# A change to a kernel

A Trainium2 kernel in Tile. Each change is traced through the code before it is run; then its result is given, and at the end why.

## The inputs

From the reference program:

~~~python
D_MODEL = 2048
BATCH = 1
SEQ = 512
DEPTH = 1
HEAD_DIM = 128
ATTN_WIDTH = D_MODEL // 2
ATTN_HEADS = ATTN_WIDTH // HEAD_DIM
POOL_WIDTH = D_MODEL // 2
POOL_WINDOWS = (2, 4, 8, 16)
POOL_GROUPS = len(POOL_WINDOWS)
POOL_GROUP_WIDTH = POOL_WIDTH // POOL_GROUPS
DILATED_PATTERNS = ((128, 1), (512, 4), (2048, 16))
SUB_BLOCK = 128
D_FF = 4 * D_MODEL
ROPE_THETA = 10000.0
LN_EPS = 1e-5
DEEPNORM_ALPHA = (2.0 * DEPTH) ** 0.25
DEEPNORM_BETA = (8.0 * DEPTH) ** -0.25
IN_SPLITS = (ATTN_WIDTH, 2 * ATTN_WIDTH, 3 * ATTN_WIDTH, 3 * ATTN_WIDTH + POOL_WIDTH,
             3 * ATTN_WIDTH + POOL_WIDTH + D_MODEL)
IN_WIDTH = 3 * ATTN_WIDTH + POOL_WIDTH + 2 * D_MODEL
kernel_name = "dilated_attn_pool_gated_hybrid_deepnorm"
_drawn_inputs = setup_inputs
def setup_inputs(seed: int = 0) -> dict:
    key = jax.random.key(seed)
    ks = jax.random.split(key, 20)
    f32 = jnp.float32
    def nrm(k, shape, fan_in, gain=1.0):
        return jax.random.normal(k, shape, f32) * (gain * fan_in ** -0.5)
    x = jax.random.normal(ks[0], (BATCH, SEQ, D_MODEL), f32)
    positions = (jnp.arange(SEQ, dtype=jnp.int32)[None, :]
                 + jax.random.randint(ks[1], (BATCH, 1), 0, 1024, dtype=jnp.int32))
    w_in = jnp.concatenate([
        nrm(ks[2], (DEPTH, D_MODEL, 2 * ATTN_WIDTH), D_MODEL),
        nrm(ks[3], (DEPTH, D_MODEL, ATTN_WIDTH), D_MODEL, DEEPNORM_BETA),
        nrm(ks[4], (DEPTH, D_MODEL, POOL_WIDTH), D_MODEL),
        nrm(ks[5], (DEPTH, D_MODEL, 2 * D_MODEL), D_MODEL),
    ], axis=-1)
    w_pool = nrm(ks[6], (DEPTH, POOL_GROUPS, POOL_GROUP_WIDTH, POOL_GROUP_WIDTH), POOL_GROUP_WIDTH)
    pool_scale = 1.0 + 0.1 * jax.random.normal(ks[7], (DEPTH, POOL_WIDTH), f32)
    w_branch_attn = nrm(ks[8], (DEPTH, ATTN_WIDTH, D_MODEL), ATTN_WIDTH, DEEPNORM_BETA)
    w_branch_pool = nrm(ks[9], (DEPTH, POOL_WIDTH, D_MODEL), POOL_WIDTH, DEEPNORM_BETA)
    w_out = nrm(ks[10], (DEPTH, D_MODEL, D_MODEL), D_MODEL, DEEPNORM_BETA)
    ln_mix_g = 1.0 + 0.05 * jax.random.normal(ks[11], (DEPTH, D_MODEL), f32)
    ln_mix_b = 0.02 * jax.random.normal(ks[12], (DEPTH, D_MODEL), f32)
    w_ff1 = nrm(ks[13], (DEPTH, D_MODEL, D_FF), D_MODEL, DEEPNORM_BETA)
    w_ff2 = nrm(ks[14], (DEPTH, D_FF, D_MODEL), D_FF, DEEPNORM_BETA)
    ln_ff_g = 1.0 + 0.05 * jax.random.normal(ks[15], (DEPTH, D_MODEL), f32)
    ln_ff_b = 0.02 * jax.random.normal(ks[16], (DEPTH, D_MODEL), f32)
    return {"x": x, "positions": positions, "w_in": w_in, "w_pool": w_pool,
            "pool_scale": pool_scale, "w_branch_attn": w_branch_attn,
            "w_branch_pool": w_branch_pool, "w_out": w_out, "ln_mix_g": ln_mix_g,
            "ln_mix_b": ln_mix_b, "w_ff1": w_ff1, "w_ff2": w_ff2,
            "ln_ff_g": ln_ff_g, "ln_ff_b": ln_ff_b}
def setup_inputs(seed=0):
    import zlib
    import numpy as np
    out = dict(_drawn_inputs(seed))
    spreads = {}
    factors = {'pool_scale': 4.09, 'w_branch_attn': 3.165, 'ln_mix_b': 2.89, 'ln_ff_b': 2.902}
    for name, (base, spread) in spreads.items():
        noise = np.random.default_rng([zlib.crc32(name.encode()), seed]).standard_normal(out[name].shape)
        drawn = base * np.exp(spread * noise) if base else spread * noise
        out[name] = __import__('jax').numpy.asarray(drawn.astype(out[name].dtype))
    for name, factor in factors.items():
        out[name] = (out[name] * factor).astype(out[name].dtype)
    return out
~~~

## The kernel

This version passes the check below.

~~~python
from contextlib import ExitStack
import numpy as np
import concourse.bass as bass
import concourse.tile as tile
from concourse import mybir
from concourse._compat import with_exitstack
F32 = mybir.dt.float32
F32R = mybir.dt.float32r
I32 = mybir.dt.int32
AF = mybir.ActivationFunctionType
OP = mybir.AluOpType
PSUM = bass.MemoryType.PSUM
P = 128
S = 512
DM = 2048
HD = 128
NH = 8
AW = 1024
PW = 1024
DFF = 8192
WINDOWS = (2, 4, 8, 16)
PATTERNS = ((128, 1), (512, 4), (2048, 16))
THETA = 10000.0
EPS = 1e-5
ALPHA = 2.0 ** 0.25
SCALE = HD ** -0.5
NEG = -3.0e38
TWO_PI = 2.0 * np.pi
KK = 2
C_MADD, C_CNT, C_ID, C_RC, C_IF, C_W = 0, 512, 1024, 1152, 1216, 1217
def shape_constants():
    c = np.zeros((P, C_W), np.float32)
    q = np.arange(P)[:, None]
    for blk in range(4):
        dist = P * (3 - blk) + q - np.arange(P)[None, :]
        cnt = np.zeros((P, P), np.float32)
        for window, dilation in PATTERNS:
            cnt += (dist >= 0) & (dist % dilation == 0) & (dist <= window)
        c[:, C_CNT + blk * P:C_CNT + (blk + 1) * P] = cnt
        c[:, C_MADD + blk * P:C_MADD + (blk + 1) * P] = np.where(cnt > 0, 0.0, NEG)
    c[:, C_ID:C_ID + P] = np.eye(P)
    for g, w in enumerate(WINDOWS):
        c[:, C_RC + 16 * g:C_RC + 16 * g + 16] = 1.0 / np.minimum(np.arange(1, 17), w)
    half = HD // 2
    f = np.float64(THETA) ** (-np.arange(half, dtype=np.float64) / half)
    c[:, C_IF] = np.concatenate([f, f])
    return c
class Group:
    def __init__(self, w, nk, mode, act, evac, toks=(0, 4), side=()):
        self.w, self.nk, self.mode, self.act, self.evac = w, nk, mode, act, evac
        self.toks, self.side = toks, list(side)
        self.before = None
        self.ps = None
        self.order = (0, 1, 2, 3)
@with_exitstack
def decoder_layer(ctx: ExitStack, tc: tile.TileContext, x, positions, w_in, w_pool, pool_scale,
                  w_branch_attn, w_branch_pool, w_out, ln_mix_g, ln_mix_b, w_ff1, w_ff2,
                  ln_ff_g, ln_ff_b, consts, vectors, out, h_parts, h_rest, y_parts):
    nc = tc.nc
    G = ctx.enter_context(tc.tile_pool(name="G", bufs=1))
    PSs = ctx.enter_context(ExitStack())
    PS = PSs.enter_context(tc.tile_pool(name="PS", bufs=1, space=PSUM))
    ctx.enter_context(tc.manual_schedule())
    cst = G.tile([P, C_W], F32, name="cst")
    vec = G.tile([P, 40], F32, name="vec")
    psc, gcol, bcol = vec[:, :8], vec[:, 8:24], vec[:, 24:40]
    nh = G.tile([P, 1], F32, name="nh")
    stats = G.tile([P, 4, 4, 6], F32, name="stats")
    mv = G.tile([P, 4, 4], F32, name="mv")
    ident = cst[:, C_ID:C_ID + P]
    def split(dst_h, dst_l, src):
        nc.scalar.activation(dst_h, src, AF.Copy)
        nc.vector.tensor_tensor(dst_l, src, dst_h.bitcast(F32), op=OP.subtract)
    def act_tiles():
        return ([G.tile([P, 4, S], F32R, name="aH", bufs=4) for _ in range(4)],
                [G.tile([P, 4, S], F32R, name="aL", bufs=4) for _ in range(4)])
    groups, steps = [], []
    def add(*a, **k):
        g = Group(*a, **k)
        groups.append(g)
        return g
    raw, hi, lo = {}, {}, {}
    def load(i):
        if not isinstance(steps[i], tuple):
            return steps[i].load()
        g, k0 = steps[i]
        raw[i] = G.tile([P, KK, 512], F32, name="wr", bufs=3)
        nc.sync.dma_start(raw[i], g.w[k0 * P:(k0 + KK) * P, :].rearrange("(k p) n -> p k n", p=P))
    def split_w(i):
        if not isinstance(steps[i], tuple):
            return steps[i].split()
        hi[i] = G.tile([P, KK, 512], F32R, name="wh", bufs=3)
        lo[i] = G.tile([P, KK, 512], F32R, name="wl", bufs=3)
        split(hi[i], lo[i], raw.pop(i))
    def mult(i, mid):
        g, k0 = steps[i]
        t0, t1 = g.toks
        wh, wl = hi.pop(i), lo.pop(i)
        nb = 4 if g.mode == "ws" else t1 - t0
        if k0 == 0 and (g.mode == "ts" or t0 == 0):
            g.ps = [PS.tile([P, 512], F32, name="mm", bufs=6) for _ in range(nb)]
        for b in range(nb):
            if b == nb // 2:
                mid()
            for k in range(KK):
                ah, al = g.act(k0 + k)
                first, last = k0 + k == 0, k0 + k == g.nk - 1
                if g.mode == "ws":
                    c = slice(b * P, (b + 1) * P)
                    t = slice(t0 * P, t1 * P)
                    o = g.ps[b][:, t]
                    pairs = ((wh[:, k, c], ah[:, t]), (wh[:, k, c], al[:, t]), (wl[:, k, c], ah[:, t]))
                else:
                    t = slice((t0 + b) * P, (t0 + b + 1) * P)
                    o = g.ps[b]
                    pairs = ((ah[:, t], wh[:, k, :]), (ah[:, t], wl[:, k, :]), (al[:, t], wh[:, k, :]))
                for j, (l, r) in enumerate(pairs):
                    nc.tensor.matmul(o, l, r, start=first and j == 0, stop=last and j == 2)
    pos = [0, 0, 0]
    late = []
    def more():
        fill(pos[1] - 2)
    def fill(i):
        while pos[1] < min(i + 3, len(steps)):
            if pos[0] == pos[1]:
                load(pos[0])
                pos[0] += 1
            split_w(pos[1])
            pos[1] += 1
            while pos[0] < min(pos[1] + 3, len(steps)):
                load(pos[0])
                pos[0] += 1
    def emit(gs):
        for g in gs:
            n = g.nk // KK
            side = list(g.side)
            if g.before is not None:
                g.before()
            for s in range(n):
                i = pos[2]
                fill(i)
                take = -(-len(side) // (n - s))
                now, side = side[:take], side[take:]
                def mid():
                    if late:
                        late.pop(0)()
                    for f in now:
                        (f[0] if isinstance(f, tuple) else f)()
                mult(i, mid)
                pos[2] += 1
                if s == n - 1:
                    for b in g.order[:len(g.ps)]:
                        g.evac(b, g.ps[b])
                for f in now:
                    if isinstance(f, tuple):
                        f[1]()
    def cols(w, n0):
        return w[:, n0:n0 + 512]
    L1s = ExitStack()
    L1 = L1s.enter_context(tc.tile_pool(name="L1", bufs=1))
    xs = []
    for c in range(4):
        xs.append(L1.tile([P, 4, 512], F32, name="xs", tag=f"mg{c}"))
    xv = x.rearrange("(t p) d -> p t d", p=P)
    xH, xL = act_tiles()
    def x_load(c, q):
        nc.sync.dma_start(xs[c][:, :, q * 256:(q + 1) * 256], xv[:, :, c * 512 + q * 256:c * 512 + (q + 1) * 256])
    def x_t(k):
        p = PS.tile([P, S], F32, name="tp", bufs=1) if k % 2 else PS.tile([P, S], F32, name="sc", bufs=1)
        for t in range(4):
            nc.tensor.transpose(p[:, t * P:(t + 1) * P], xs[k // 4][:, t, (k % 4) * P:(k % 4 + 1) * P], ident)
        split(xH[k // 4][:, k % 4, :], xL[k // 4][:, k % 4, :], p)
    def xact(k):
        return xH[k // 4][:, k % 4, :], xL[k // 4][:, k % 4, :]
    ypH = [None] * 8
    ypL = [None] * 8
    mg = [None] * 4
    qT, kT, oH, oL = [None] * NH, [None] * NH, [None] * NH, [None] * NH
    vt = {}
    uu = {}
    def u_evac(n):
        def f(b, p):
            if b % 2 == 0:
                uu[2 * n + b // 2] = TA[0].tile([P, 2, S], F32, name="uu", bufs=2)
            nc.scalar.activation(uu[2 * n + b // 2][:, b % 2, :], p, AF.Copy)
        return f
    wp = {}
    def wpool_load():
        wp["r"] = L1.tile([P, 4, 2, 256], F32, name="wpr", tag="mg0")
        wp["h"] = L1.tile([P, 4, 2, 256], F32R, name="wph", tag="mg1")
        wp["l"] = L1.tile([P, 4, 2, 256], F32R, name="wpl", tag="mg2")
        for g in range(4):
            nc.sync.dma_start(wp["r"][:, g], w_pool[g].rearrange("(k p) d -> p k d", p=P))
    def wpool_split():
        split(wp["h"], wp["l"], wp["r"])
    pooled = {}
    def pool_sum(g):
        u = uu[g]
        s, m = u, 1
        while m < WINDOWS[g]:
            d = TA[0].tile([P, 2, S], F32, name="ss", bufs=2)
            nc.vector.tensor_copy(d[:, :, :m], s[:, :, :m])
            nc.vector.tensor_add(d[:, :, m:], s[:, :, m:], s[:, :, :S - m])
            s, m = d, 2 * m
        pooled[g] = s
    def pool_diff(g):
        s, u = pooled[g], uu.pop(g)
        d = s
        rc = cst[:, C_RC + 16 * g:C_RC + 16 * g + 16]
        for b in range(2):
            nc.vector.tensor_mul(d[:, b, :16], s[:, b, :16], rc)
        nc.vector.tensor_sub(d[:, :, :16], d[:, :, :16], u[:, :, :16])
        nc.vector.scalar_tensor_tensor(d[:, :, 16:], s[:, :, 16:], 1.0 / WINDOWS[g], u[:, :, 16:],
                                       op0=OP.mult, op1=OP.subtract)
        hl = L1.tile([P, 2, 2, S], F32R, name="phl", tag="mg3")
        split(hl[:, 0], hl[:, 1], d)
        pooled[g] = (hl[:, 0], hl[:, 1])
    def pool_map(g):
        h, l = pooled.pop(g)
        for b in range(2):
            p = PS.tile([P, S], F32, name="tp" if b else "sc", bufs=1)
            for k in range(2):
                c = slice(b * P, (b + 1) * P)
                for j, (a, r) in enumerate(((wp["h"], h), (wp["h"], l), (wp["l"], h))):
                    nc.tensor.matmul(p, a[:, g, k, c], r[:, k, :], start=k == 0 and j == 0,
                                     stop=k == 1 and j == 2)
            e = 2 * g + b
            ypH[e] = L1.tile([P, S], F32R, name="ypH", tag=f"q{e}")
            ypL[e] = L1.tile([P, S], F32R, name="ypL", tag=f"k{e}")
            nc.scalar.activation(ypH[e], p, AF.Copy, scale=psc[:, e:e + 1])
            nc.vector.scalar_tensor_tensor(ypL[e], p, psc[:, e:e + 1], ypH[e].bitcast(F32),
                                           op0=OP.mult, op1=OP.subtract)
    def yp_evac(n):
        def f(b, p):
            if b == 0:
                mg[n] = L1.tile([P, 4, S], F32, name="mg", tag=f"mg{n}")
            nc.scalar.activation(mg[n][:, b, :], p, AF.Copy)
        return f
    rope = {}
    def rope_tables():
        pi = TB[0].tile([P, S], I32, name="pi")
        nc.sync.dma_start(pi, bass.AP(tensor=positions.tensor, offset=positions.offset, ap=[[0, P], [1, S]]))
        ang = TB[0].tile([P, S], F32, name="ang")
        nc.vector.tensor_copy(ang, pi)
        nc.vector.tensor_scalar(ang, ang, cst[:, C_IF:C_IF + 1], None, op0=OP.mult)
        n = TB[0].tile([P, S], F32, name="n")
        magic = 12582912.0
        nc.vector.tensor_scalar(n, ang, 1.0 / TWO_PI, magic, op0=OP.mult, op1=OP.add)
        nc.vector.tensor_scalar(n, n, magic, None, op0=OP.subtract)
        c1 = 6.28125
        c2 = float(np.float32(np.floor((TWO_PI - c1) * 2.0 ** 21) / 2.0 ** 21))
        c3 = TWO_PI - c1 - c2
        for c in (c1, c2, c3):
            nc.vector.scalar_tensor_tensor(ang, n, -c, ang, op0=OP.mult, op1=OP.add)
        nc.vector.tensor_scalar(ang, ang, 3.1415925, -3.1415925, op0=OP.min, op1=OP.max)
        sn = TB[0].tile([P, S], F32, name="sn")
        cs = TB[0].tile([P, S], F32, name="cs")
        nc.scalar.activation(n, ang, AF.Abs)
        nc.scalar.activation(sn, ang, AF.Sin)
        hp = TB[0].tile([P, 1], F32, name="hp")
        nc.vector.memset(hp, float(np.pi / 2))
        nc.scalar.activation(cs, n, AF.Sin, bias=hp, scale=-1.0)
        nc.vector.tensor_scalar(sn[64:], sn[64:], -1.0, None, op0=OP.mult)
        rope["s"], rope["c"] = sn, cs
    def qk_evac(dst, n, letter):
        def f(b, p):
            h = 4 * n + b
            dst[h] = L1.tile([P, S], F32, name=letter + "T", tag=f"{letter}{h}")
            a = TB[0].tile([P, S], F32, name="ra", bufs=2)
            r = TB[0].tile([P, S], F32, name="rb", bufs=2)
            nc.vector.tensor_mul(r[:64], p[64:], rope["s"][64:])
            nc.vector.tensor_mul(r[64:], p[:64], rope["s"][:64])
            nc.vector.tensor_mul(a, p, rope["c"])
            nc.vector.tensor_add(dst[h], a, r)
        return f
    def v_evac(n):
        def f(b, p):
            if not vt:
                vt["v"] = L1.tile([P, 4, AW], F32, name="v")
            nc.scalar.activation(vt["v"][:, b, n * 512:(n + 1) * 512], p, AF.Copy)
        return f
    sm, pT, st = {}, {}, {}
    def s1a(i):
        h, qb = divmod(i, 4)
        n = (qb + 1) * P
        p = PS.tile([P, S], F32, name="sc", bufs=1)
        nc.tensor.matmul(p[:, :n], qT[h][:, qb * P:(qb + 1) * P], kT[h][:, :n], start=True, stop=True)
        sm[i] = TC[0].tile([P, S], F32, name="sm", bufs=4)
        st[i] = TC[0].tile([P, 4], F32, name="st", bufs=4)
        o = C_MADD + (3 - qb) * P
        nc.vector.tensor_add(sm[i][:, :n], p[:, :n], cst[:, o:o + n])
        nc.vector.reduce_max(st[i][:, 0:1], sm[i][:, :n], axis=mybir.AxisListType.X)
        nc.vector.tensor_scalar(st[i][:, 1:2], st[i][:, 0:1], -SCALE, None, op0=OP.mult)
        nc.scalar.activation(sm[i][:, :n], sm[i][:, :n], AF.Exp, bias=st[i][:, 1:2], scale=SCALE)
    def s1b(i):
        h, qb = divmod(i, 4)
        n = (qb + 1) * P
        o = C_CNT + (3 - qb) * P
        nc.vector.scalar_tensor_tensor(sm[i][:, :n], sm[i][:, :n], 1.0, cst[:, o:o + n], op0=OP.mult,
                                       op1=OP.mult, accum_out=st[i][:, 2:3])
        nc.vector.reciprocal(st[i][:, 3:4], st[i][:, 2:3])
        nc.scalar.activation(sm[i][:, :n], sm[i][:, :n], AF.Copy, scale=st[i][:, 3:4])
    def s2(i):
        h, qb = divmod(i, 4)
        if qb == 0:
            pT[h] = TC[0].tile([P, 4, S], F32, name="pT")
        p = PS.tile([P, S], F32, name="tp", bufs=1)
        for k in range(qb + 1):
            nc.tensor.transpose(p[:, k * P:(k + 1) * P], sm[i][:, k * P:(k + 1) * P], ident)
        nc.vector.tensor_copy(pT[h][:, :qb + 1, qb * P:(qb + 1) * P],
                              p[:, :(qb + 1) * P].rearrange("p (k q) -> p k q", q=P))
        sm.pop(i)
    def s3(h):
        p = PS.tile([P, S], F32, name="tp", bufs=1)
        for k in range(4):
            nc.tensor.matmul(p[:, k * P:], vt["v"][:, k, h * HD:(h + 1) * HD], pT[h][:, k, k * P:],
                             start=k == 0, stop=k == 3)
        oH[h] = L1.tile([P, S], F32R, name="oH", tag=f"q{h}")
        oL[h] = L1.tile([P, S], F32R, name="oL", tag=f"k{h}")
        split(oH[h], oL[h], p)
    def attention(s):
        def mid():
            if 0 <= s - 1 < 32:
                s1b(s - 1)
            if 0 <= s - 3 < 32:
                s2(s - 3)
            if s < 32:
                s1a(s)
        def end():
            if 0 <= s - 3 < 32 and (s - 3) % 4 == 3:
                s3((s - 3) // 4)
        return mid, end
    def gp_evac(n):
        def f(b, p):
            g = TC[0].tile([P, S], F32, name="sg", bufs=2)
            nc.scalar.activation(g, p, AF.Sigmoid)
            nc.vector.tensor_mul(mg[n][:, b, :], mg[n][:, b, :], g)
        return f
    sA = {}
    def ga_evac(n):
        def f(b, p):
            if b == 0:
                sA[n] = TC[0].tile([P, 4, S], F32, name="sA", tag="pT", bufs=1)
            nc.scalar.activation(sA[n][:, b, :], p, AF.Sigmoid)
        return f
    mH, mL = [None] * 4, [None] * 4
    def ba_evac(n):
        def f(b, p):
            nc.vector.tensor_mul(sA[n][:, b, :], sA[n][:, b, :], p)
            nc.vector.tensor_add(mg[n][:, b, :], mg[n][:, b, :], sA[n][:, b, :])
        return f
    def m_split(n):
        def f():
            mH[n] = G.tile([P, 4, S], F32R, name="aH", bufs=4)
            mL[n] = G.tile([P, 4, S], F32R, name="aL", bufs=4)
            for b in range(4):
                split(mH[n][:, b, :], mL[n][:, b, :], mg[n][:, b, :])
        return f
    L2 = {}
    acc = []
    yv = x.rearrange("(t p) d -> p t d", p=P)
    def o_evac(n, t0):
        def f(b, p):
            t = t0 + b
            a = acc[t][:, n * 512:(n + 1) * 512]
            nc.vector.scalar_tensor_tensor(a, a, ALPHA, p, op0=OP.mult, op1=OP.add)
            nc.vector.bn_stats(stats[:, t, n, :], a)
        return f
    def ln_stat(t):
        nc.vector.bn_aggr(mv[:, t, 0:2], stats[:, t])
        nc.vector.tensor_scalar(mv[:, t, 2:3], mv[:, t, 1:2], EPS, None, op0=OP.add)
        nc.gpsimd.tensor_tensor(mv[:, t, 3:4], mv[:, t, 2:3], nh, op=OP.pow)
    yH, yL = mH, mL
    def ln1_norm(t0):
        for t in (t0, t0 + 1):
            ln_stat(t)
        for t in (t0, t0 + 1):
            nc.vector.tensor_scalar(acc[t], acc[t], mv[:, t, 0:1], mv[:, t, 3:4],
                                    op0=OP.subtract, op1=OP.mult)
    def ln1_t(t0, j):
        p = PS.tile([P, 2, 2 * P], F32, name="sc" if j % 2 else "tp", bufs=1)
        y = L2["p"].tile([P, 2, 2 * P], F32, name="rl", bufs=2)
        for e in range(2):
            k = 2 * j + e
            for t in range(2):
                nc.tensor.transpose(p[:, e, t * P:(t + 1) * P], acc[t0 + t][:, k * P:(k + 1) * P], ident)
        for e in range(2):
            k = 2 * j + e
            nc.scalar.activation(y[:, e], p[:, e], AF.Identity, bias=bcol[:, k:k + 1], scale=gcol[:, k:k + 1])
        c = slice(2 * j % 4, 2 * j % 4 + 2)
        t = slice(t0 * P, (t0 + 2) * P)
        split(yH[j // 2][:, c, t], yL[j // 2][:, c, t], y)
    def ln1_side(t0):
        return [lambda: ln1_norm(t0)] + [lambda j=j: ln1_t(t0, j) for j in range(8)]
    def ln1_finish(t, op, v):
        nc.vector.tensor_tensor(acc[t], acc[t], L2[v], op=op)
    def y_save(t):
        if t < 2:
            for n in (1, 3):
                c = slice(n * 512, (n + 1) * 512)
                nc.vector.tensor_tensor(acc[t + 2][:, c], acc[t + 2][:, c], acc[t][:, c], op=OP.subtract)
        nc.gpsimd.dma_start(y_parts[t], acc[t])
    def yact(k):
        return yH[k // 4][:, k % 4, :], yL[k // 4][:, k % 4, :]
    def ff1_evac(g):
        R = {}
        def parts(j):
            tags = ("h4", "h5", "h6") if j == 0 or g == 15 else ("h1", "h2", "h3")
            r = R.pop(j)
            for d, a, b, op in ((4, 0, 2, OP.add), (5, 4, 1, OP.subtract), (6, 1, 0, OP.subtract), (7, 3, 5, OP.subtract)):
                nc.vector.tensor_tensor(r[:, d], r[:, a], r[:, b], op=op)
            h = L2["p"].tile([P, 8, 256], F32R, name="hpH", tag=tags[1])
            l = L2["p"].tile([P, 8, 256], F32R, name="hpL", tag=tags[2])
            s = 0 if g >= 14 else 1
            split(h[:, s:], l[:, s:], r[:, s:])
            q = 2 * (g % 2) + j
            for e, v in enumerate((h, l)):
                nc.gpsimd.dma_start(h_parts[g // 2, e, :, :, q].rearrange("s p f -> p s f"), v[:, 1:].bitcast(F32))
                if g >= 14:
                    nc.gpsimd.dma_start(h_rest[e, :, q], v[:, 0].bitcast(F32))
        r4, todo = [], []
        def f(b, p):
            if g < 15:
                r = L2["p"].tile([P, S], F32, name="rl", bufs=2)
            else:
                if not r4:
                    r4.append(L2["p"].tile([P, 4, S], F32, name="r4", tag="w4"))
                r = r4[0][:, b]
            nc.scalar.activation(r, p, AF.Relu)
            if g == 15:
                todo.append((b, r))
                if len(todo) == 4:
                    for b, r in todo:
                        rest_of(b, r)
            else:
                rest_of(b, r)
        def rest_of(b, r):
            j = b % 2
            if b < 2:
                R[j] = L2["p"].tile([P, 8, 256], F32, name="hpR", tag="h4" if j == 0 or g == 15 else "h1")
            nc.scalar.activation(R[j][:, 2 * (b // 2):2 * (b // 2) + 2], r, AF.Square)
            if b >= 2:
                if g == 15:
                    parts(j)
                else:
                    late.append(lambda: parts(j))
        return f
    MO = (("11", 1), ("21", 3), ("22", 7), ("11", 4), ("E", 6), ("22", 5), ("21", 2))
    first_tags = {"11": "w0", "21": "w1", "22": "w2", "12": "w3", "E": "w4"}
    hop, part, PS2 = {}, {}, [None]
    seeded = {1: (2, 0), 2: (2, 512), 6: (0, 0), 3: (0, 512)}
    def h_load(c, m):
        v = L2["p"].tile([P, 2, 4, 256], F32R, name="hop", tag=f"h{m}")
        for e in range(2):
            nc.gpsimd.dma_start(v[:, e], h_parts[c, e, MO[m][1] - 1])
        hop[m] = v
    def w_rows(c, k):
        return w_ff2[c * 1024:(c + 1) * 1024].rearrange("(a k b p) n -> k p a b n", a=2, k=2, b=2)[k]
    class Unit:
        def __init__(self, c, u):
            self.c, self.u, self.b, self.tag, self.next = c, u, {}, {}, None
        def get(self, role):
            self.b[role] = L2["p"].tile([P, 4, 512], F32, name="w2", tag=self.tag[role])
            if role != "E":
                k, n = int(role[0]) - 1, int(role[1]) - 1
                c0 = self.u * 1024 + n * 512
                for a in range(2):
                    nc.sync.dma_start(self.b[role][:, 2 * a:2 * a + 2], w_rows(self.c, k)[:, a, :, c0:c0 + 512])
        def give(self, role, new):
            if self.next is None:
                spare.append(self.tag[role])
            else:
                self.next.tag[new] = self.tag[role]
                if new != "E":
                    self.next.get(new)
    class Piece:
        def __init__(self, unit, j):
            self.u, self.j = unit, j
        def load(self):
            pass
        def split(self):
            u, j = self.u, self.j
            b = u.b
            m, half = divmod(j, 2)
            self.h = G.tile([P, KK, 512], F32R, name="wh", bufs=3)
            self.l = G.tile([P, KK, 512], F32R, name="wl", bufs=3)
            split(self.h, self.l, b[MO[m][0]][:, 2 * half:2 * half + 2])
            tt = nc.vector.tensor_tensor
            if j == 3:
                tt(b["11"], b["12"], b["11"], op=OP.subtract)
            elif j == 5:
                u.get("E")
                tt(b["E"], b["22"], b["12"], op=OP.subtract)
                u.give("12", "11")
            elif j == 7:
                tt(b["22"], b["22"], b["11"], op=OP.subtract)
                u.give("11", "21")
            elif j == 9:
                tt(b["21"], b["21"], b["22"], op=OP.subtract)
                u.give("E", "22")
            elif j == 11:
                u.give("22", "12")
            elif j == 13:
                u.give("21", "E")
        def mult(self):
            u, (m, half) = self.u, divmod(self.j, 2)
            if half == 0:
                u.ps = PS2[0].tile([P, 2, 512], F32, name="pp", bufs=4)
            a = hop[m]
            for t in range(2):
                for k in range(KK):
                    q = 2 * half + k
                    s = slice(t * P, (t + 1) * P)
                    ah, al = a[:, 0, q, s], a[:, 1, q, s]
                    for j, (l, r) in enumerate(((ah, self.h[:, k]), (ah, self.l[:, k]), (al, self.h[:, k]))):
                        nc.tensor.matmul(u.ps[:, t], l, r, start=q + j == 0, stop=q == 3 and j == 2)
            if half:
                p = part[u.u, m]
                if u.c == 0 and m not in seeded:
                    nc.scalar.activation(p, u.ps, AF.Copy)
                else:
                    nc.vector.tensor_tensor(p, p, u.ps, op=OP.add)
                if u.u == 1:
                    h_load(u.c + 1, m)
                elif u.c == 7 and m in (2, 3, 4):
                    tail_load(m)
    spare, kept, rest, rows = [], [], {}, {}
    def bcast(v):
        return bass.AP(tensor=v.tensor, offset=v.offset, ap=[[0, P], [1, DM]])
    def tail_load(m):
        if m == 2:
            rest["h"] = L2["p"].tile([P, 2, 4, 256], F32R, name="hop", tag="h2")
            for e in range(2):
                nc.gpsimd.dma_start(rest["h"][:, e], h_rest[e])
        else:
            rest[m] = L2["p"].tile([P, DM], F32, name="ln", tag=f"h{m}")
            nc.gpsimd.dma_start(rest[m], bcast(ln_ff_g if m == 3 else ln_ff_b))
    class Last:
        def __init__(self, j):
            self.j = j
        def load(self):
            n, k, a = self.j // 4, self.j // 2 % 2, self.j % 2
            self.r = G.tile([P, KK, 512], F32, name="wr", bufs=3)
            nc.sync.dma_start(self.r, w_rows(7, k)[:, a, :, (2 + n) * 512:(3 + n) * 512])
        def split(self):
            if self.j < 3:
                h = G.tile([P, KK, 512], F32R, name="wh", bufs=3)
                l = G.tile([P, KK, 512], F32R, name="wl", bufs=3)
            else:
                v = L2["p"].tile([P, 2, KK, 512], F32R, name="wk", tag=spare.pop(0))
                h, l = v[:, 0], v[:, 1]
            split(h, l, self.r)
            kept.append((h, l))
    def combine(u):
        def f(m, a, b):
            return lambda: nc.vector.tensor_tensor(part[u, m], part[u, a], part[u, b], op=OP.add)
        return [f(5, 0, 5), f(4, 5, 4), f(2, 2, 5), f(2, 2, 3), f(6, 6, 4), f(3, 3, 4), f(1, 1, 0)]
    def block(t, n):
        return rows[n // 2, t // 2][:, t % 2, n % 2]
    ov = out.rearrange("(t p) d -> p t d", p=P)
    def ln_out(t):
        ln_stat(t)
        for u in range(2):
            a, c = rows[u, t // 2][:, t % 2], slice(u * 1024, (u + 1) * 1024)
            g, b = (rest[m][:, c].rearrange("p (n c) -> p n c", n=2) for m in (3, 4))
            nc.vector.scalar_tensor_tensor(a, a, mv[:, t, 0:1], g, op0=OP.subtract, op1=OP.mult)
            nc.vector.scalar_tensor_tensor(a, a, mv[:, t, 3:4], b, op0=OP.mult, op1=OP.add)
            nc.sync.dma_start(ov[:, t, c], a.rearrange("p n c -> p (n c)"))
    OFF = {"q": 0, "k": AW, "v": 2 * AW, "u": 3 * AW, "ga": 3 * AW + PW, "gp": 3 * AW + PW + DM}
    def win(name, n):
        return cols(w_in, OFF[name] + n * 512)
    U = [add(win("u", n), 16, "ws", xact, u_evac(n)) for n in range(2)]
    V = [add(win("v", n), 16, "ts", xact, v_evac(n)) for n in range(2)]
    Bp = [add(cols(w_branch_pool, n * 512), 8, "ws", lambda k: (ypH[k], ypL[k]), yp_evac(n)) for n in range(4)]
    Q = [add(win("q", n), 16, "ws", xact, qk_evac(qT, n, "q")) for n in range(2)]
    K = [add(win("k", n), 16, "ws", xact, qk_evac(kT, n, "k")) for n in range(2)]
    GP = [add(win("gp", n), 16, "ws", xact, gp_evac(n)) for n in range(4)]
    GB = []
    for n in range(4):
        GB.append(add(win("ga", n), 16, "ws", xact, ga_evac(n)))
        GB.append(add(cols(w_branch_attn, n * 512), 8, "ws", lambda k: (oH[k], oL[k]), ba_evac(n)))
    mact = lambda k: (mH[k // 4][:, k % 4, :], mL[k // 4][:, k % 4, :])
    O = [add(cols(w_out, n * 512), 16, "ts", mact, o_evac(n, 0)) for n in range(3)]
    O += [add(cols(w_out, 1536), 16, "ts", mact, o_evac(3, t0), toks=(t0, t0 + 2)) for t0 in (0, 2)]
    F = [add(cols(w_ff1, 0), 16, "ws", yact, lambda b, p: None, toks=(0, 2)),
         add(cols(w_ff1, 0), 16, "ws", yact, ff1_evac(0), toks=(2, 4))]
    F += [add(cols(w_ff1, n * 512), 16, "ws", yact, ff1_evac(n)) for n in range(1, 16)]
    for g in F:
        g.order = (0, 2, 1, 3)
    units = [Unit(c, u) for c in range(8) for u in range(2)][:-1]
    for a, b in zip(units, units[1:]):
        a.next = b
    units[0].tag = dict(first_tags)
    pieces = [Piece(u, j) for u in units for j in range(14)]
    for g in groups:
        for k in range(0, g.nk, KK):
            steps.append((g, k))
    steps += pieces + [Last(j) for j in range(8)]
    TA, TB, TC = [None], [None], [None]
    nc.scalar.dma_start(cst[:, C_ID:C_ID + P], consts[:, C_ID:C_ID + P])
    for c, q, w in ((0, 0, 0), (0, 1, 1), (1, 0, 2), (1, 1, None), (2, 0, None), (2, 1, None), (3, 0, None), (3, 1, None)):
        x_load(c, q)
        if w is not None:
            load(w)
    pos[0] = 3
    nc.scalar.dma_start(vec, vectors)
    nc.scalar.dma_start(cst[:, C_ID + P:], consts[:, C_ID + P:])
    nc.scalar.dma_start(cst[:, :C_ID], consts[:, :C_ID])
    nc.vector.memset(nh, -0.5)
    warm = L1.tile([P, 512], mybir.dt.bfloat16, name="warm", tag="q0")
    nc.vector.memset(warm, 0.0)
    p = PS.tile([P, 512], F32, name="mm", bufs=6)
    for i in range(8):
        nc.tensor.matmul(p, warm[:, :P], warm, start=True, stop=True)
    x_t(0)
    x_t(1)
    U[0].side = [lambda k=k: x_t(k) for k in range(2, 16)] + [wpool_load]
    with tc.tile_pool(name="TA", bufs=1) as TA[0]:
        U[1].side = [wpool_split]
        for g in range(4):
            (U[1], V[0])[g // 2].side += [lambda g=g: pool_sum(g), lambda g=g: pool_diff(g), lambda g=g: pool_map(g)]
        emit(U)
        emit(V)
        emit(Bp[:1])
    with tc.tile_pool(name="TB", bufs=1) as TB[0]:
        Bp[2].side = [rope_tables]
        emit(Bp[1:])
        emit(Q + K)
    with tc.tile_pool(name="TC", bufs=1) as TC[0]:
        at = [attention(s) for s in range(36)]
        for n in range(4):
            GP[n].side = at[8 * n:8 * n + 8]
        GB[0].side = at[32:]
        emit(GP)
        for n in range(4):
            if n == 3:
                GB[7].side = [m_split(0), m_split(1), m_split(2)]
            emit(GB[2 * n:2 * n + 2])
        m_split(3)()
    L1s.close()
    L2s = ctx.enter_context(ExitStack())
    L2["p"] = L2s.enter_context(tc.tile_pool(name="L2", bufs=1))
    for t in range(4):
        acc.append(L2["p"].tile([P, DM], F32, name="acc", tag=f"w{t}"))
        nc.scalar.dma_start(acc[t], yv[:, t])
    L2["g"] = L2["p"].tile([P, DM], F32, name="ln", tag="h0")
    L2["b"] = L2["p"].tile([P, DM], F32, name="ln", tag="w4")
    for v, w in (("g", ln_mix_g), ("b", ln_mix_b)):
        nc.scalar.dma_start(L2[v], bcast(w))
    l0, l2 = ln1_side(0), ln1_side(2)
    nop = lambda: None
    O[4].side = [l0[0], nop] + l0[1:7]
    F[0].side = [(l2[0], l0[7]), l0[8]] + l2[1:7]
    F[1].side = [l2[7], l2[8]] + [nop] * 6
    F[2].side = [lambda v=v: nc.scalar.activation(L2[v], L2[v], AF.Copy, scale=ALPHA) for v in "gb"]
    for t in range(4):
        F[2].side.append(lambda t=t: ln1_finish(t, OP.mult, "g"))
        F[3].side.append(lambda t=t: ln1_finish(t, OP.add, "b"))
    F[4].side = [lambda t=t: y_save(t) for t in range(4)]
    F[15].side = [lambda r=r: units[0].get(r) for r in ("11", "21", "22", "12")] + [lambda: h_load(0, 0)]
    F[16].side = [nop] * 4 + [lambda m=m: h_load(0, m) for m in (1, 2, 3)]
    emit(O)
    emit(F[:1])
    F[1].ps = F[0].ps
    emit(F[1:])
    PSs.close()
    PS2[0] = ctx.enter_context(tc.tile_pool(name="PS2", bufs=1, space=PSUM))
    for m in (4, 5, 6):
        h_load(0, m)
    tiles = [G.tile([P, 2, 2, 512], F32, name="part", tag="aH" if i < 4 else "aL", bufs=4) for i in range(7)]
    for u in range(2):
        for i, (a, b) in enumerate(((1, 2), (6, 3))):
            part[u, a], part[u, b] = tiles[2 * u + i][:, :, 0], tiles[2 * u + i][:, :, 1]
            rows[u, 1 - i] = tiles[2 * u + i]
        part[u, 0], part[u, 4], part[u, 5] = tiles[4 + u][:, 0], tiles[4 + u][:, 1], tiles[6][:, u]
        for m, (t, c) in seeded.items():
            c += u * 1024
            nc.sync.dma_start(part[u, m], y_parts[t:t + 2, :, c:c + 512].rearrange("t p c -> p t c"))
    for p in pieces:
        fill(pos[2])
        if late:
            late.pop(0)()
        p.mult()
        pos[2] += 1
        if p.j == 13 and (p.u.c, p.u.u) == (6, 1):
            late.extend(combine(1))
    late.extend(combine(0))
    for n in range(2):
        for t in range(4):
            late.append(lambda t=t, n=n: nc.vector.bn_stats(stats[:, t, n, :], block(t, n)))
    for t in range(4):
        ps = PS2[0].tile([P, 2, 512], F32, name="pp", bufs=4)
        s = slice(t % 2 * P, (t % 2 + 1) * P)
        for j in range(8):
            if t == 0:
                more()
            n, k, a = j // 4, j // 2 % 2, j % 2
            op = (rest["h"], hop[6], hop[0], hop[1])[2 * (t // 2) + k]
            h, l = kept[j]
            for e in range(KK):
                ah, al = op[:, 0, 2 * a + e, s], op[:, 1, 2 * a + e, s]
                for i, (x0, w0) in enumerate(((ah, h[:, e]), (ah, l[:, e]), (al, h[:, e]))):
                    nc.tensor.matmul(ps[:, n], x0, w0, start=j % 4 + e + i == 0, stop=j % 4 == 3 and e == 1 and i == 2)
        while late:
            late.pop(0)()
        v = rows[1, t // 2][:, t % 2]
        nc.vector.tensor_tensor(v, v, ps, op=OP.add)
        for n in (2, 3):
            nc.vector.bn_stats(stats[:, t, n, :], block(t, n))
        ln_out(t)
_INS = ["x", "positions", "w_in", "w_pool", "pool_scale", "w_branch_attn", "w_branch_pool", "w_out",
        "ln_mix_g", "ln_mix_b", "w_ff1", "w_ff2", "ln_ff_g", "ln_ff_b"]
def kernel(**inputs):
    import concourse.bacc as bacc
    from concourse.bass_utils import run_bass_kernel_spmd
    nc = bacc.Bacc("TRN2", target_bir_lowering=False, num_devices=1)
    arrays, args = {}, []
    def give(name, a):
        a = np.ascontiguousarray(a)
        arrays[f"in_{name}"] = a
        args.append(nc.dram_tensor(f"in_{name}", a.shape, mybir.dt.from_np(a.dtype), kind="ExternalInput").ap())
    for name in _INS:
        give(name, np.asarray(inputs[name])[0])
    give("consts", shape_constants())
    give("vectors", np.concatenate([np.asarray(inputs[n])[0].reshape(-1, P).T
                                    for n in ("pool_scale", "ln_mix_g", "ln_mix_b")], axis=1))
    args.append(nc.dram_tensor("out_0", (S, DM), F32, kind="ExternalOutput").ap())
    args.append(nc.dram_tensor("h_parts", (8, 2, 7, P, 4, 256), F32, kind="Internal").ap())
    args.append(nc.dram_tensor("h_rest", (2, P, 4, 256), F32, kind="Internal").ap())
    args.append(nc.dram_tensor("y_parts", (4, P, DM), F32, kind="Internal").ap())
    with tile.TileContext(nc) as tc:
        decoder_layer(tc, *args)
    r = run_bass_kernel_spmd(nc, [arrays], core_ids=[0])
    return r.results[0]["out_0"].reshape(1, S, DM)
~~~

## The check

Each version is built for the chip and then run in the instruction-level simulator with its race detector on. The run must end, and the outputs must be finite and agree with the reference within bounds. A version can fail by a data race, a semaphore race, a deadlock, NaN or inf, wrong values, a read of memory that it has not written, or a refusal by the build. The simulator fills memory that was never written with NaN and refuses most reads of bytes that still belong to an earlier tile. Tile gives a tile its slot at its first write; tiles of one tag take their slots in the order in which the code first writes them, while other ready work may be reordered; a deadlock over slots is found when the kernel is built.

## Change 1, to the kernel above

~~~diff
--- before.py
+++ after.py
@@ -403,47 +403,38 @@
     def yact(k):
         return yH[k // 4][:, k % 4, :], yL[k // 4][:, k % 4, :]
     def ff1_evac(g):
+        def parts(j):
+            a, b, c = ("h1", "h2", "h3") if j else ("h4", "h5", "h6")
+            r = R[j]
+            for d, x0, x1, op in ((4, 0, 2, OP.add), (5, 4, 1, OP.subtract), (6, 1, 0, OP.subtract), (7, 3, 5, OP.subtract)):
+                nc.vector.tensor_tensor(r[:, d], r[:, x0], r[:, x1], op=op)
+            h = L2["p"].tile([P, 7, 256], F32R, name="hpH", tag=b)
+            l = L2["p"].tile([P, 7, 256], F32R, name="hpL", tag=c)
+            split(h, l, r[:, 1:])
+            for e, v in enumerate((h, l)):
+                nc.gpsimd.dma_start(h_parts[g // 2, e, :, :, 2 * (g % 2) + j].rearrange("s p f -> p s f"), v.bitcast(F32))
+        def plain_parts():
+            h = L2["p"].tile([P, 2, 4, 256], F32R, name="hpH", tag="h5")
+            l = L2["p"].tile([P, 2, 4, 256], F32R, name="hpL", tag="h6")
+            split(h, l, R["all"])
+            for e, v in enumerate((h, l)):
+                for j in range(2):
+                    nc.gpsimd.dma_start(h_rest[e, :, :, 2 * (g % 2) + j], v[:, j].bitcast(F32))
         R = {}
-        def parts(j):
-            tags = ("h4", "h5", "h6") if j == 0 or g == 15 else ("h1", "h2", "h3")
-            r = R.pop(j)
-            for d, a, b, op in ((4, 0, 2, OP.add), (5, 4, 1, OP.subtract), (6, 1, 0, OP.subtract), (7, 3, 5, OP.subtract)):
-                nc.vector.tensor_tensor(r[:, d], r[:, a], r[:, b], op=op)
-            h = L2["p"].tile([P, 8, 256], F32R, name="hpH", tag=tags[1])
-            l = L2["p"].tile([P, 8, 256], F32R, name="hpL", tag=tags[2])
-            s = 0 if g >= 14 else 1
-            split(h[:, s:], l[:, s:], r[:, s:])
-            q = 2 * (g % 2) + j
-            for e, v in enumerate((h, l)):
-                nc.gpsimd.dma_start(h_parts[g // 2, e, :, :, q].rearrange("s p f -> p s f"), v[:, 1:].bitcast(F32))
-                if g >= 14:
-                    nc.gpsimd.dma_start(h_rest[e, :, q], v[:, 0].bitcast(F32))
-        r4, todo = [], []
-        def f(b, p):
-            if g < 15:
-                r = L2["p"].tile([P, S], F32, name="rl", bufs=2)
-            else:
-                if not r4:
-                    r4.append(L2["p"].tile([P, 4, S], F32, name="r4", tag="w4"))
-                r = r4[0][:, b]
-            nc.scalar.activation(r, p, AF.Relu)
-            if g == 15:
-                todo.append((b, r))
-                if len(todo) == 4:
-                    for b, r in todo:
-                        rest_of(b, r)
-            else:
-                rest_of(b, r)
-        def rest_of(b, r):
-            j = b % 2
-            if b < 2:
-                R[j] = L2["p"].tile([P, 8, 256], F32, name="hpR", tag="h4" if j == 0 or g == 15 else "h1")
-            nc.scalar.activation(R[j][:, 2 * (b // 2):2 * (b // 2) + 2], r, AF.Square)
-            if b >= 2:
-                if g == 15:
-                    parts(j)
+        def f(b, p):
+            if not R:
+                if g < 14:
+                    for j in range(2):
+                        R[j] = L2["p"].tile([P, 8, 256], F32, name="hpR", tag=("h4", "h1")[j])
                 else:
-                    late.append(lambda: parts(j))
+                    R["all"] = L2["p"].tile([P, 2, 4, 256], F32, name="hpR", tag="h4")
+                    R[0], R[1] = R["all"][:, 0], R["all"][:, 1]
+            t = lambda b: R[b % 2][:, 2 * (b // 2):2 * (b // 2) + 2]
+            nc.scalar.activation(t(b), p, AF.Relu)
+            if b == 3:
+                for b in range(4):
+                    nc.scalar.activation(t(b), t(b), AF.Square)
+                late.extend([lambda: parts(0), lambda: parts(1)] if g < 14 else [plain_parts])
         return f
     MO = (("11", 1), ("21", 3), ("22", 7), ("11", 4), ("E", 6), ("22", 5), ("21", 2))
     first_tags = {"11": "w0", "21": "w1", "22": "w2", "12": "w3", "E": "w4"}
@@ -520,37 +511,45 @@
                     nc.scalar.activation(p, u.ps, AF.Copy)
                 else:
                     nc.vector.tensor_tensor(p, p, u.ps, op=OP.add)
-                if u.u == 1:
+                if u.u == 1 and u.c < 6:
                     h_load(u.c + 1, m)
-                elif u.c == 7 and m in (2, 3, 4):
+                elif u.u == 1:
                     tail_load(m)
-    spare, kept, rest, rows = [], [], {}, {}
+    spare, rest, rows = [], {}, {}
     def bcast(v):
         return bass.AP(tensor=v.tensor, offset=v.offset, ap=[[0, P], [1, DM]])
     def tail_load(m):
-        if m == 2:
-            rest["h"] = L2["p"].tile([P, 2, 4, 256], F32R, name="hop", tag="h2")
+        if m < 4:
+            rest[m] = L2["p"].tile([P, 2, 4, 256], F32R, name="hop", tag=f"h{m}")
             for e in range(2):
-                nc.gpsimd.dma_start(rest["h"][:, e], h_rest[e])
-        else:
+                nc.gpsimd.dma_start(rest[m][:, e], h_rest[e, :, m])
+        elif m < 6:
             rest[m] = L2["p"].tile([P, DM], F32, name="ln", tag=f"h{m}")
-            nc.gpsimd.dma_start(rest[m], bcast(ln_ff_g if m == 3 else ln_ff_b))
+            nc.gpsimd.dma_start(rest[m], bcast(ln_ff_g if m == 4 else ln_ff_b))
     class Last:
         def __init__(self, j):
-            self.j = j
+            self.n, self.k, self.a = j // 4, j // 2 % 2, j % 2
+            self.ring = j < 11
         def load(self):
-            n, k, a = self.j // 4, self.j // 2 % 2, self.j % 2
             self.r = G.tile([P, KK, 512], F32, name="wr", bufs=3)
-            nc.sync.dma_start(self.r, w_rows(7, k)[:, a, :, (2 + n) * 512:(3 + n) * 512])
+            nc.sync.dma_start(self.r, w_rows(7, self.k)[:, self.a, :, self.n * 512:(self.n + 1) * 512])
+        def mult(self, t, o):
+            op = rest[2 * self.k + t // 2]
+            s = slice(t % 2 * P, (t % 2 + 1) * P)
+            for e in range(KK):
+                q = 2 * self.a + e
+                ah, al = op[:, 0, q, s], op[:, 1, q, s]
+                first, last = self.k + q == 0, self.k == 1 and q == 3
+                for i, (l, r) in enumerate(((ah, self.h[:, e]), (ah, self.l[:, e]), (al, self.h[:, e]))):
+                    nc.tensor.matmul(o, l, r, start=first and i == 0, stop=last and i == 2)
         def split(self):
-            if self.j < 3:
-                h = G.tile([P, KK, 512], F32R, name="wh", bufs=3)
-                l = G.tile([P, KK, 512], F32R, name="wl", bufs=3)
+            if self.ring:
+                self.h = G.tile([P, KK, 512], F32R, name="wh", bufs=3)
+                self.l = G.tile([P, KK, 512], F32R, name="wl", bufs=3)
             else:
                 v = L2["p"].tile([P, 2, KK, 512], F32R, name="wk", tag=spare.pop(0))
-                h, l = v[:, 0], v[:, 1]
-            split(h, l, self.r)
-            kept.append((h, l))
+                self.h, self.l = v[:, 0], v[:, 1]
+            split(self.h, self.l, self.r)
     def combine(u):
         def f(m, a, b):
             return lambda: nc.vector.tensor_tensor(part[u, m], part[u, a], part[u, b], op=OP.add)
@@ -562,7 +561,7 @@
         ln_stat(t)
         for u in range(2):
             a, c = rows[u, t // 2][:, t % 2], slice(u * 1024, (u + 1) * 1024)
-            g, b = (rest[m][:, c].rearrange("p (n c) -> p n c", n=2) for m in (3, 4))
+            g, b = (rest[m][:, c].rearrange("p (n c) -> p n c", n=2) for m in (4, 5))
             nc.vector.scalar_tensor_tensor(a, a, mv[:, t, 0:1], g, op0=OP.subtract, op1=OP.mult)
             nc.vector.scalar_tensor_tensor(a, a, mv[:, t, 3:4], b, op0=OP.mult, op1=OP.add)
             nc.sync.dma_start(ov[:, t, c], a.rearrange("p n c -> p (n c)"))
@@ -587,7 +586,7 @@
     F += [add(cols(w_ff1, n * 512), 16, "ws", yact, ff1_evac(n)) for n in range(1, 16)]
     for g in F:
         g.order = (0, 2, 1, 3)
-    units = [Unit(c, u) for c in range(8) for u in range(2)][:-1]
+    units = [Unit(c, u) for c in range(7) for u in range(2)]
     for a, b in zip(units, units[1:]):
         a.next = b
     units[0].tag = dict(first_tags)
@@ -595,7 +594,8 @@
     for g in groups:
         for k in range(0, g.nk, KK):
             steps.append((g, k))
-    steps += pieces + [Last(j) for j in range(8)]
+    ends = [Last(j) for j in range(16)]
+    steps += pieces + ends
     TA, TB, TC = [None], [None], [None]
     nc.scalar.dma_start(cst[:, C_ID:C_ID + P], consts[:, C_ID:C_ID + P])
     for c, q, w in ((0, 0, 0), (0, 1, 1), (1, 0, 2), (1, 1, None), (2, 0, None), (2, 1, None), (3, 0, None), (3, 1, None)):
@@ -682,25 +682,30 @@
             late.pop(0)()
         p.mult()
         pos[2] += 1
-        if p.j == 13 and (p.u.c, p.u.u) == (6, 1):
-            late.extend(combine(1))
-    late.extend(combine(0))
+    late.extend(combine(0) + combine(1))
     for n in range(2):
+        ps = [PS2[0].tile([P, 2, 512], F32, name="pp", bufs=4) for _ in range(2)]
+        for g in ends[4 * n:4 * n + 4]:
+            fill(pos[2])
+            for t in range(4):
+                g.mult(t, ps[t // 2][:, t % 2])
+                if late:
+                    late.pop(0)()
+            pos[2] += 1
+        for T in range(2):
+            v = rows[0, T][:, :, n]
+            nc.vector.tensor_tensor(v, v, ps[T], op=OP.add)
         for t in range(4):
             late.append(lambda t=t, n=n: nc.vector.bn_stats(stats[:, t, n, :], block(t, n)))
     for t in range(4):
         ps = PS2[0].tile([P, 2, 512], F32, name="pp", bufs=4)
-        s = slice(t % 2 * P, (t % 2 + 1) * P)
-        for j in range(8):
+        for g in ends[8:]:
             if t == 0:
-                more()
-            n, k, a = j // 4, j // 2 % 2, j % 2
-            op = (rest["h"], hop[6], hop[0], hop[1])[2 * (t // 2) + k]
-            h, l = kept[j]
-            for e in range(KK):
-                ah, al = op[:, 0, 2 * a + e, s], op[:, 1, 2 * a + e, s]
-                for i, (x0, w0) in enumerate(((ah, h[:, e]), (ah, l[:, e]), (al, h[:, e]))):
-                    nc.tensor.matmul(ps[:, n], x0, w0, start=j % 4 + e + i == 0, stop=j % 4 == 3 and e == 1 and i == 2)
+                fill(pos[2])
+                pos[2] += 1
+                if late:
+                    late.pop(0)()
+            g.mult(t, ps[:, g.n - 2])
         while late:
             late.pop(0)()
         v = rows[1, t // 2][:, t % 2]
@@ -725,8 +730,8 @@
     give("vectors", np.concatenate([np.asarray(inputs[n])[0].reshape(-1, P).T
                                     for n in ("pool_scale", "ln_mix_g", "ln_mix_b")], axis=1))
     args.append(nc.dram_tensor("out_0", (S, DM), F32, kind="ExternalOutput").ap())
-    args.append(nc.dram_tensor("h_parts", (8, 2, 7, P, 4, 256), F32, kind="Internal").ap())
-    args.append(nc.dram_tensor("h_rest", (2, P, 4, 256), F32, kind="Internal").ap())
+    args.append(nc.dram_tensor("h_parts", (7, 2, 7, P, 4, 256), F32, kind="Internal").ap())
+    args.append(nc.dram_tensor("h_rest", (2, P, 4, 4, 256), F32, kind="Internal").ap())
     args.append(nc.dram_tensor("y_parts", (4, P, DM), F32, kind="Internal").ap())
     with tile.TileContext(nc) as tc:
         decoder_layer(tc, *args)
~~~

### Trace

1. The diff in order.
- `ff1_evac`: `parts(j)` now writes 7-slot `hpH`/`hpL` under tags h5/h6 or h2/h3. The new `plain_parts` reads `R["all"]` (tag h4), writes `hpH` (h5) and `hpL` (h6), and stores to `h_rest`. `f` does Relu straight into R, then Square in place. All part work, g = 15 included, goes to `late`. The `r4` tile (w4) and the `rl` use here are gone.
- `Piece.mult`: `h_load(c+1)` only for c < 6, otherwise `tail_load(m)`.
- `tail_load`: m 0..3 load plain operands into tags h0..h3; m 4 and 5 load the LN vectors into h4 and h5.
- `Last`: 16 items. Items 0..10 use the wh/wl ring, items 11..15 use `spare` tags.
- `ln_out`: the vectors are now `rest[4]` and `rest[5]`.
- `units`: 14, for c 0..6; `ends` is appended to `steps`.
- The tail loop: both halves of chunk 7 are plain products in `pp` PSUM tiles.
- DRAM shapes: `h_parts` has 7 chunks, `h_rest` is (2, P, 4, 4, 256).

2. `f` and the evacuation order. `g.order = (0, 2, 1, 3)`, so b = 0 creates R, and b = 3 is the last call and squares all four. Out `t(b)` is [P, 2, 256] against p of [P, 512]; both hold 512 elements per partition. ScalarE may read PSUM and write SBUF. R[j] slots 0..3 are all written: b = j fills 0 and 1, and b = j + 2 fills 2 and 3. `parts` then writes 4, 5, 6, 7 from slots 0, 2; 4, 1; 1, 0; 3, 5, each written earlier. The split reads slots 1..7. Closed.

3. Is the DRAM layout of `h_rest` consistent? The store is `h_rest[e, :, :, 2 * (g % 2) + j]`, [P, 4, 256], from `v[:, j]`, [P, 4, 256]. Slot = 2·k + token half and q = 2a + j. The load `h_rest[e, :, m]` gives [P, 4, 256] indexed by q. `Last.mult` takes `rest[2 * self.k + t // 2]` with q = 2a + e, matching `w_rows`' (a k b p). Closed.

4. Steady-state slots in FF1. After group g < 14, `late` holds parts(0) and parts(1). The following group has 8 steps and each `mid` pops one, so both run in its steps 0 and 1. R of the following group is first written at its step 7. Tags h4, h5, h6, h1, h2, h3 therefore turn over in code order. For g = 13, both run in `F[15]` (g = 14), steps 0 and 1. For g = 14, `plain_parts` runs in `F[16]` step 0, using h4, h5, h6; the loads of h1, h2, h3 come at `F[16]` steps 4, 5, 6. These close.

5. What happens after g = 15? `F[16]` is the last group. Its b = 3 call, at step 7, executes `late.extend(... else [plain_parts])`. No further `mid` follows. Which line next pops `late`? After `emit(F[1:])` the code is `PSs.close()`, the PS2 pool, and then:
`for m in (4, 5, 6): h_load(0, m)`.
Neither of these pops. The next pop is in `for p in pieces: fill(pos[2]); if late: late.pop(0)()`. So `plain_parts` of g = 15 is emitted after the three loads. The old code ran `parts(j)` at once when g was 15; that branch was removed.

6. The slots involved. The L2 pool has bufs=1, and `h_load` uses `tag=f"h{m}"`.
- Tag h4: R["all"] of g = 15, then hop[4]. The slot of hop[4] frees after the last reader of R["all"], which is the `split(h, l, R["all"])` in `plain_parts`.
- Tag h5: hpH of g = 14, then hop[5], then hpH of g = 15, in the order of first writes in the code.
- Tag h6: hpL of g = 14, then hop[6], then hpL of g = 15.
The first instruction of the g = 15 split writes hpH under h5, so it needs hop[5] released.

7. Can hop[5] be released before hop[4] is filled? hop[5] is filled by gpsimd DMAs emitted after those of hop[4] in the same queue, so its DMA already stands behind one that waits. Even setting the queue aside, hop[5]'s last readers are the matmuls with m = 5, first in unit (0, 0) and finally in unit (0, 1); only after the latter does `h_load(1, 5)` replace it. In each unit, pieces j = 8, 9 (m = 4) precede j = 10, 11 (m = 5). The Trainium skill's TensorE page states that MATMULs start and complete in program order. So, with `tc.manual_schedule()` keeping the matmuls in code order, hop[5]'s release waits for a matmul on hop[4].

8. The cycle. The write of hop[4] waits for R["all"] to be released. That waits for the split in `plain_parts`, which waits for slot h5. That waits for hop[5]'s release, which waits for matmuls behind those that read hop[4]. hop[4] waits for the first link. Could reordering break it? The first writes within tag h5 keep their code order, and the data dependencies on hop[4] are fixed. No schedule satisfies all of them.

9. Could the order within one tag be the other way, so that hpH of g = 15 comes first? The closure calls `L2["p"].tile` only when popped, which follows `h_load(0, 5)` in the code; both the tile() call and the first write come later. The cycle stands.

10. The remaining places. `tail_load` at (6, 1): m 0..5 replace hop[m] just after its last matmul, and `rest[0..3]` are all loaded before `ends` use them. `spare`: the last unit gives at j = 5, 7, 9, 11, 13, five tags, and items 11..15 pop five. Items 8, 9, 10 hold the three wh/wl slots to the end, and nothing later needs the ring.

11. Tail order: `combine(0) + combine(1)` gives 14 entries, and the n = 0 block pops up to 16, so `rows[0, T]` is combined before `ps` is added. Each accumulation group has its own 2 KiB bank in `ps[t // 2][:, t % 2]`. `start` needs k + q = 0 and `stop` needs k = 1, q = 3, which fit the order a, k of the items: j = 0 has k = 0, a = 0, and j = 3 has k = 1, a = 1. Closed.

12. Build-level shapes and operands in the new code are legal as traced, and the h tags stay at 8 KiB, so no space or operand refusal is met earlier. The single fault is the postponed `plain_parts` of g = 15 behind `h_load(0, 4)`, `h_load(0, 5)` and `h_load(0, 6)`. The slot cycle over h4 and h5 is certain on every schedule, so the forecast is a deadlock, found when the kernel is built.

Verdict before the run: it deadlocks (chance of passing: 3 in 100).

### Result

The version deadlocked.

~~~text
DeadlockException: Deadlock detected!
Tile hop_12063 (needed by I-12064, InstDMACopy from kernel.py::446) is waiting for a slot of tag 'h4' of pool 'L2' (bufs=1); all of that tag's slots are held by hpR_12050.
Tile w2_12153 (needed by I-12154, InstDMACopy from kernel.py::459) is waiting for a slot of tag 'w3' of pool 'L2' (bufs=1); all of that tag's slots are held by w2_11652.
If the tiles on a line above must be live at the same time, raise bufs= for their tag or give some of them another tag.
  line 736, in kernel: with tile.TileContext(nc) as tc:
~~~

## Trying a fix

Steps 5 to 8 of the trace found this fault. `hop_12063` is `hop[4]`, refused tag `h4` because `hpR_12050`, the `R["all"]` of g = 15, still awaits `plain_parts`. The `w3` line names `w2_12153` behind `w2_11652`, likely weights stalled downstream. The repair drains `late` before these loads.

~~~diff
--- before.py
+++ after.py
@@ -666,4 +666,6 @@
     PSs.close()
     PS2[0] = ctx.enter_context(tc.tile_pool(name="PS2", bufs=1, space=PSUM))
+    while late:
+        late.pop(0)()
     for m in (4, 5, 6):
         h_load(0, m)
~~~

The drain emits the g = 15 split and its `h_rest` stores first, so `h4`, `h5` and `h6` each pass from FF1 to `hop` in code order. `late` holds only that one closure there, and it uses no PSUM, so closing `PS` does not hurt it. No space is added. The remaining risk is a fault in the rewritten tail that the deadlock hid; the five spare tags, the `h_rest` indices and the bank starts all match on a recount. Chance of passing: 90 in 100.

The patched version passed the check.

The run confirms that draining `late` before `for m in (4, 5, 6):` removes the deadlock, and that the rewritten tail agrees with the reference; the patched version was not run on a chip. The patch cures the fault for the check. It gives up only the deferral of the g = 15 `plain_parts` into the pieces; the direct `h_rest` products and the in-place Relu and Square stay.

## Why change 1 failed

The rule comes from the statement of the check: tiles of one tag are first written in the order in which the code writes them. With one slot per tag, a tile whose last reader sits in a deferred closure must not have a successor whose first write precedes that closure, if the closure itself waits for work that needs that successor. Here it waits for slot `h5`, which `hop[5]` gives back only after matmuls that stand behind those on `hop[4]`. Before the change, `parts(j)` ran at once when `g == 15`, which protected the same three loads.

On a chip. The build stops while the instructions are being ordered, so no program exists and nothing reaches a chip.

The trace in hindsight. The forecast was right, and by the real cause. Steps 5 to 8 decided it, and step 9 rightly closed the opposite order, since both the tile call and the first write, which takes the slot, are inside the closure. The result confirms the h4 pair by name; the h5 link is not named in the message and rests on the code. The trace did not foresee the secondary w3 wait. The build stop left steps 10 and 11 untested; the patched version keeps that tail code and passes, which agrees with their closures. No step rested on left-out lines.

To carry over. When work on single-slot tags is moved from an immediate call into a deferred list, find the next place that pops the list and look for other tiles of those tags that are first written before it. Where there is one, check that the deferred work waits for nothing that needs that tile; where it does, pop the list before that write.
